# A change to a kernel

A Trainium2 kernel in Tile. Each change is traced through the code before it is run; then its result is given, and at the end why.

## The inputs

From the reference program:

~~~python
D_MODEL = 1024
BATCH = 1
SEQ = 256
DEPTH = 1
CHUNK = 64
Q_BLOCK = 128
EPS = 1e-6
FOX_HEADS = 4
FOX_DIM = 128
GDN_HEADS = 4
GDN_DK = 128
GDN_DV = 128
GDN_CONV = 4
SB_HEADS = 4
SB_DIM = 128
MEM_TOKENS = 256
MEM_HEADS = 4
MEM_DIM = 128
D_FF = 2816
FFN_CONV = 3
N_BRANCH = 3
FOX_W = FOX_HEADS * FOX_DIM
GDN_KW = GDN_HEADS * GDN_DK
GDN_VW = GDN_HEADS * GDN_DV
SB_W = SB_HEADS * SB_DIM
MEM_W = MEM_HEADS * MEM_DIM
IN_SPLITS = (
    FOX_W, FOX_W, FOX_W, FOX_HEADS,
    GDN_KW, GDN_KW, GDN_VW, GDN_HEADS, GDN_HEADS, GDN_VW,
    SB_W, SB_W, SB_W,
    N_BRANCH * D_MODEL,
)
N_IN = sum(IN_SPLITS)
RET_WIDTH = D_MODEL // 2
RET_HEADS = 4
RET_HEAD_DIM = RET_WIDTH // RET_HEADS
CONV_WIDTH = D_MODEL - RET_WIDTH
CONV_GROUPS = 8
CONV_K = 3
MIX_WIDTH = RET_WIDTH + CONV_WIDTH
IN_COLS = 4 * RET_WIDTH + 3 * CONV_WIDTH
CHUNK_2 = 128
ROPE_BASE = 10000.0
N_GROUPS = 8
EXPERTS_PER_GROUP = 8
N_EXPERTS = N_GROUPS * EXPERTS_PER_GROUP
TOP_K = 2
MOE_BLOCK = 128
def setup_inputs(seed=0):
    out = dict(first_inputs(seed))
    for name, value in second_inputs(seed + 1).items():
        if name != "x":
            out[name + "_2"] = value
    return out
def setup_inputs(seed=0):
    import zlib
    import numpy as np
    out = dict(_drawn_inputs(seed))
    spreads = {}
    factors = {'fox_qnorm': 5.192,
     'fox_knorm': 7.632,
     'gdn_onorm': 3.56,
     'gate_bias': 8.0,
     'norm_xq': 8.0,
     'norm_mem': 8.0,
     'mq_norm': 8.0,
     'mk_norm': 8.0,
     'ffn_conv_b': 4.565,
     'ret_gn_w_2': 5.577,
     'norm2_w_2': 3.207,
     'router_g_b_2': 8.0,
     'router_e_b_2': 8.0,
     'final_norm_w_2': 2.845}
    for name, (base, spread) in spreads.items():
        noise = np.random.default_rng([zlib.crc32(name.encode()), seed]).standard_normal(out[name].shape)
        drawn = base * np.exp(spread * noise) if base else spread * noise
        out[name] = __import__('jax').numpy.asarray(drawn.astype(out[name].dtype))
    for name, factor in factors.items():
        out[name] = (out[name] * factor).astype(out[name].dtype)
    return out
~~~

## The kernel

This version passes the check below. Parts that the changes do not touch are left out, as marked.

~~~python
import math
from contextlib import ExitStack
import numpy as np
import concourse.bass as bass
import concourse.tile as tile
from concourse import mybir
from concourse._compat import with_exitstack
F32 = mybir.dt.float32
F32R = mybir.dt.float32r
I32 = mybir.dt.int32
BF16 = mybir.dt.bfloat16
AF = mybir.ActivationFunctionType
# ... lines 13 to 16 left out
P = 128
T = 256
D = 1024
NE = 64
CAP = 32
# ... lines 22 to 124 left out
class _Sched:
# ... lines 126 to 146 left out
    def step(self, g):
        prev, e0, end0 = self.cur, self.emitted, self.end
# ... lines 149 to 155 left out
        if self.emitted > e0:
            g.ready = max(g.ready, self.end + 0.15)
        done = self.emitted > e0 or not alive
# ... lines 159 to 185 left out
    def wait(self, name, n=1):
# ... lines 187 to 195 left out
        self.tiles, self.per = tiles, per
# ... lines 197 to 209 left out
def kernel_body(ctx: ExitStack, tc: tile.TileContext, I: dict, out: bass.AP):
    nc = tc.nc
    sc = _Sched()
    ACT, DVE, POOL = _Engine(sc, "ACT", nc.scalar), _Engine(sc, "DVE", nc.vector), _Engine(sc, "POOL", nc.gpsimd)
    PE, SP = nc.tensor, nc.sync
    spawn, run, drain, done, wait, banks, STALL = sc.spawn, sc.run, sc.drain, sc.done, sc.wait, sc.banks, sc.STALL
# ... lines 216 to 218 left out
    def bank(tag, counted=True):
        if counted:
            sc.live[tag] += 1
            assert sc.live[tag] <= sc.cap[tag], tag
        return psum.tile([P, 512], F32, name="pb" + tag, tag=tag, bufs=sc.cap[tag])
# ... lines 224 to 228 left out
        if DBG is not None and name in DBG:
            SP.dma_start(DBG[name], ap)
    def mm(o, l, r, start, stop):
        PE.matmul(o, l, r, start=start, stop=stop, skip_group_check=True)
        n = 1
        for d in r.shape[1:]:
            n *= d
        if r.dtype == F32R:
            sc.charge("PE", 0.00042 * n + 0.008 if n >= 256 else 0.21)
        else:
            sc.charge("PE", max(0.1, 0.00167 * n + 0.01))
# ... lines 240 to 246 left out
    one = keep.tile([P, 1], F32, name="one")
# ... lines 248 to 253 left out
    def copy(o, i, **k):
        ACT.activation(o, i, AF.Copy, **k)
# ... lines 256 to 259 left out
    def split(hi, lo, src):
        copy(hi, src)
# ... lines 262 to 267 left out
    def load_x(c):
        s = slice(c * 256, (c + 1) * 256)
# ... lines 270 to 286 left out
    def warm(n):
        pb = bank("mm", False)
        for _ in range(n):
            nc.tensor.matmul(pb, wk, wk[:, None, :].to_broadcast([P, 4, P]), start=True, stop=True, skip_group_check=True)
# ... lines 291 to 293 left out
    def add_ring(pool, n, name, at=0):
# ... lines 295 to 302 left out
    def add_chunk(w, r0, nr, c0, ncol, mode):
        specs.append((w[r0:r0 + nr, c0:c0 + ncol].rearrange("(k p) n -> p k n", p=P), nr // P, ncol, mode))
    hi_q, lo_q, pieces = {}, {}, {}
    st = {"hi": 0, "lo": 0, "pos": 0, "raw": None}
    between = {}
    def emit_hi():
        n = st["hi"]
        ap, a, b, mode = specs[n // 2]
        if n % 2 == 0:
# ... lines 312 to 319 left out
            for f in between.pop(n // 2, []):
# ... lines 321 to 327 left out
        copy(hi, src)
# ... lines 329 to 400 left out
    small = ctx.enter_context(tc.tile_pool(name="small", bufs=1, side="right"))
# ... lines 402 to 405 left out
    between[1] = [lambda: SP.dma_start(wsm, I["wsm"].rearrange("(k p) n -> p k n", p=P)),
                  lambda: SP.dma_start(cst3[:, P:], I["cst3"][:, P:]),
                  lambda: SP.dma_start(rb, I["rb"].to_broadcast([P, NRB]))]
    between[3] = [lambda: SP.dma_start(cst1, I["cst1"])]
# ... lines 410 to 428 left out
    def xt_steps(src, c, X, gname, ss):
# ... lines 430 to 438 left out
        for d, k in enumerate(ks):
            if len(X.parts) == 1:
                DVE.tensor_scalar(X[0][:, k], pb[:, d * T:(d + 1) * T], pvc(gname, k), None, op0=ALU.mult)
            else:
                copy(X[0][:, k], pb[:, d * T:(d + 1) * T], scale=pvc(gname, k))
# ... lines 444 to 452 left out
    def rsqrt_ops(t, dst, src, scale):
        a, y, q = t[:, 0], t[:, 1], t[:, 2]
        DVE.tensor_scalar(a, src, scale, EPS, op0=ALU.mult, op1=ALU.add)
        E = POOL
        DVE.tensor_scalar(q.bitcast(I32), a.bitcast(I32), 1, None, op0=ALU.arith_shift_right)
        E.tensor_scalar(y.bitcast(I32), q.bitcast(I32), -1.0, float(0x5f3759df), op0=ALU.mult, op1=ALU.add)
        E.tensor_scalar(a, a, -0.5, None, op0=ALU.mult)
        for r in range(3):
# ... lines 461 to 463 left out
            E.tensor_mul(dst if r == 2 else y, q, y)
    def rsqrt_cols(t, dst, src, scale, cols):
        def each(f):
            for c in cols:
                f(*(v[:, c:c + 1] for v in (t[:, 0], t[:, 1], t[:, 2], dst, src)))
# ... lines 469 to 476 left out
    def rsqrt_steps(dst, src, scale, n):
        t = small.tile([P, 3, n], F32, name="rsq", tag="rsq%d" % n, bufs=4)
        rsqrt_ops(t, dst, src, scale)
        sc.lag(2.0)
        yield
    def rstd_steps(stt, name):
        ss, rstd, rstdB = stt
        s = small.tile([P, 2], F32, name="ssum", tag="ssum", bufs=2)
        DVE.tensor_reduce(s, ss, axis=AX.X, op=ALU.add)
        yield from rsqrt_steps(rstd, s, 1.0 / D, 2)
        yield
        if rstdB is not None:
            yield from banks(1)
            pb = bank("fg")
            for i in range(2):
                mm(pb[:, i * P:(i + 1) * P], rstd[:, i:i + 1].to_broadcast([P, P]), ident, True, True)
            yield
            copy(rstdB, pb[:, :T])
# ... lines 495 to 502 left out
    def b2(rb_, n=2):
        return rb_[:, None, :].to_broadcast([P, n, T])
# ... lines 505 to 511 left out
    def tm_piece(pb, W, X, k0, K, first, last):
        while X.ready < k0 + K:
            yield STALL
        for i in range(2):
            for k in range(K):
                s = slice(i * P, (i + 1) * P)
# ... lines 518 to 557 left out
    warm(10)
# ... lines 559 to 595 left out
    def norm_steps(items, inv, name):
# ... lines 597 to 599 left out
        yield from norm_sums([x for x, _, _ in items], pb)
# ... lines 601 to 604 left out
        for t, (x, gain, f) in enumerate(items):
            for p in range(2):
                yield from banks(1)
                pb = bank("fg")
                for q in range(4):
                    c = 8 * t + 4 * p + q
                    mm(pb[:, q * P:(q + 1) * P], r[:, c:c + 1].to_broadcast([P, P]), ident, True, True)
# ... lines 612 to 619 left out
        DVE.tensor_scalar(pvc(n, 0, w), pvc(n, 0, w), 0.5, None, op0=ALU.mult)
# ... lines 621 to 623 left out
    def post_fm(name, c, pb):
        yield from wait("rstd0")
        if name != "gt":
            yield from fmt(name, [P, 4, T])
            dst = t_[name][:, 2 * c:2 * c + 2, :]
        src = r2(pb)
        if name in ("fq", "fk", "sk"):
            DVE.tensor_mul(dst, src, b2(rstdB))
            free("mm")
        elif name == "sq":
            DVE.scalar_tensor_tensor(dst, src, SC, b2(rstdB), op0=ALU.mult, op1=ALU.mult)
            free("mm")
        elif name == "gz":
            yield from banks(1, "s2")
            y = s2([P, 2, T], "zt")
            DVE.scalar_tensor_tensor(dst, src, 0.5, b2(rstdB), op0=ALU.mult, op1=ALU.mult)
            free("mm")
            yield
            act(y, dst, AF.Tanh)
            yield
            DVE.scalar_tensor_tensor(dst, y, 1.0, dst, op0=ALU.add, op1=ALU.mult)
            free("s2")
        elif name in ("gq", "gk", "gv"):
# ... lines 647 to 655 left out
            for d in range(2):
                copy(y[:, d], pad[:, d, 3:], scale=pvc("gdn_conv", 3 * 12 + ct + d))
# ... lines 658 to 665 left out
            act(dst, y, AF.Tanh)
            yield
            DVE.scalar_tensor_tensor(dst, dst, 1.0, y, op0=ALU.add, op1=ALU.mult)
# ... lines 669 to 680 left out
    def post_tm(name, c, pb):
        yield from wait("rstd0")
        yield from fmt(name, [P, 2, 512])
        dst = t_[name]
        for i in range(2):
            copy(dst[:, i, c * 256:(c + 1) * 256], pb[:, i * T:(i + 1) * T], scale=rstd[:, i:i + 1])
# ... lines 687 to 690 left out
    def smalls():
# ... lines 692 to 714 left out
        def rbb(n):
            return rb[:, None, RB[n]:RB[n] + 4].to_broadcast([P, 2, 4])
# ... lines 717 to 727 left out
        DVE.tensor_scalar(bt, bt, 1.0, None, op0=ALU.add)
# ... lines 729 to 731 left out
        DVE.scalar_tensor_tensor(lf[:, :, 4:8], lf[:, :, 4:8], -1.0, ea[:, None, :].to_broadcast([P, 2, 4]),
# ... lines 733 to 736 left out
    def blocks(o, l, r, q0, q1):
        for q in range(q0, q1):
            for a in range(2):
                s = slice(a * 64, a * 64 + 64)
                mm(o[s, q * 64:(q + 1) * 64], l[s, q], r[s, q] if len(r.shape) == 3 else r[s], True, True)
    def gdn():
# ... lines 743 to 749 left out
        DVE.tensor_mul(rG, c1("triL")[:, None, :].to_broadcast([P, 8, 64]), g8[:, :, None].to_broadcast([P, 8, 64]))
# ... lines 751 to 765 left out
        DVE.tensor_sub(nd, r2(pg, 8), gcs[:, 0:8, None].to_broadcast([P, 8, 64]))
        free("fg", "fg")
        dT, dC = g2("dT"), nd
        DVE.tensor_add(dT, nd, c1("dmT")[:, None, :].to_broadcast([P, 8, 64]))
        DVE.tensor_sub(dC, c1("dm")[:, None, :].to_broadcast([P, 8, 64]), nd)
# ... lines 771 to 780 left out
        DVE.tensor_mul(dC, dC, be8[:, :, None].to_broadcast([P, 8, 64]))
# ... lines 782 to 788 left out
        for r, p in ((ck, pk), (cq, pq)):
            for i in range(2):
                for h in range(4):
                    for a in range(2):
                        s = slice(i * P + a * 64, i * P + a * 64 + 64)
                        c = slice((i * 4 + h) * 64, (i * 4 + h + 1) * 64)
# ... lines 795 to 800 left out
        eyeb = c1("eye")[:, None, :].to_broadcast([P, 8, 64])
        L1 = g2("Lm")
        DVE.tensor_mul(L1, L, c1("M1")[:, None, :].to_broadcast([P, 8, 64]))
# ... lines 804 to 808 left out
        def lm(b):
            m = g2("Lm")
            POOL.tensor_mul(m, L, c1("M%d" % b)[:, None, :].to_broadcast([P, 8, 64]))
# ... lines 812 to 819 left out
        copy(rs(U), pb)
        free("fg")
        yield
        for b in (2, 4, 8, 16, 32):
# ... lines 824 to 832 left out
            copy(V[:, 4:8], r2(pb, 8)[:, 4:8])
# ... lines 834 to 860 left out
        for i in range(2):
            for h in range(4):
                for a in range(2):
                    s = slice(a * 64, a * 64 + 64)
# ... lines 865 to 867 left out
        for a in range(2):
            copy(wT[:, a].rearrange("p a b -> p (a b)"), pw[a])
        free("fg", "fg")
        yield
        for i in range(2):
            yield from banks(1)
            pb = bank("fg")
            for h in range(4):
                for a in range(2):
                    s = slice(a * 64, a * 64 + 64)
                    mm(pb[s, h * P:(h + 1) * P], U[s, i * 4 + h], vb[s, i, h * P:(h + 1) * P], True, True)
            yield
            copy(u[:, i], pb)
# ... lines 881 to 885 left out
        for n in range(4):
            i, a = divmod(n, 2)
            s = slice(a * 64, a * 64 + 64)
# ... lines 889 to 918 left out
            if n < 3:
                Sn = g2("St").rearrange("p a b -> p (a b)").rearrange("p (a b) -> p a b", a=4)
                if n:
                    DVE.tensor_mul(Sn, Sp, et[:, 16 + n * 4:20 + n * 4, None].to_broadcast([P, 4, P]))
# ... lines 923 to 931 left out
    def gdn_qg():
# ... lines 933 to 939 left out
        for i in range(2):
            yield from banks(2, "s2")
            rQ = s2([P, 4, P], "rQ")
            DVE.tensor_mul(rQ, c1("triB")[:, None, :].to_broadcast([P, 4, P]),
                           glog[:, i, 4:8, None].to_broadcast([P, 4, P]))
# ... lines 945 to 958 left out
        for i in range(2):
            for what in "kv":
# ... lines 961 to 966 left out
                for d, w in ((kbg, "be"), (ktl, "et")) if what == "k" else ((vb, "beta"),):
                    DVE.tensor_mul(r2(d[:, i], 4), r2(pb, 4), sm[w][:, i * 4:i * 4 + 4, None].to_broadcast([P, 4, P]))
# ... lines 969 to 976 left out
    def gdn_out(i, po):
# ... lines 978 to 984 left out
        on = sq
        DVE.tensor_mul(on, r2(po, 4), r[:, 1, :, None].to_broadcast([P, 4, P]))
# ... lines 987 to 1005 left out
    def softmax_tail(Sb, hs, nk, vt, y, qs, scale=None, vwait=None):
# ... lines 1007 to 1009 left out
        for pb, hh in Sb:
            n = len(hh)
            DVE.tensor_reduce(mx[:, hh[0]:hh[0] + n], r2(pb[:, :n * N], n), axis=AX.X, op=ALU.max, negate=True)
# ... lines 1013 to 1018 left out
        for pb, hh in Sb:
            yield from banks(1, "s2")
            pt = s2([P, len(hh), N], "pexp")
            for q, h in enumerate(hh):
# ... lines 1023 to 1025 left out
            Pb.append((pt, hh))
            yield
        DVE.reciprocal(sm[:, hs[0]:hs[0] + len(hs)], sm[:, hs[0]:hs[0] + len(hs)])
        for pt, hh in Pb:
            DVE.tensor_mul(pt, pt, sm[:, hh[0]:hh[0] + len(hh), None].to_broadcast([P, len(hh), N]))
# ... lines 1031 to 1034 left out
        per = 512 // (n * P)
        for k0 in range(0, nk, per):
# ... lines 1037 to 1039 left out
            for kt in range(k0, k0 + m):
                for pt, hh in Pb:
                    for q, h in enumerate(hh):
# ... lines 1043 to 1049 left out
            if k0 == 0:
                copy(rs(t), pb[:, :m * n * P])
# ... lines 1052 to 1075 left out
    def fox(i):
        lf, fq, fk = t_["logf"], t_["fq"], t_["fk"]
        N = (i + 1) * P
        per = 512 // N
# ... lines 1080 to 1082 left out
        for pb, hh in Sb:
            for q, h in enumerate(hh):
# ... lines 1085 to 1087 left out
                mm(o, lf[:, 0, h:h + 1].to_broadcast([P, P]), cst1[:, oT:oT + N], False, False)
                if i == 1:
                    mm(o[:, P:], lf[:, 1, h:h + 1].to_broadcast([P, P]), c1("ntri"), False, False)
                mm(o[:, i * P:], identr, mfoxr, False, True)
                yield
        yield from softmax_tail(Sb, [0, 1, 2, 3], i + 1, lambda: t_["fv"], "ya", slice(i * P, (i + 1) * P),
# ... lines 1094 to 1166 left out
    def bg_a1():
        for n, (name, c, mode) in enumerate(order):
# ... lines 1169 to 1171 left out
            if n == 5:
                copy(identr, c1("ident"))
                copy(mfoxr, c1("mfox"))
                copy(msbr, c1("msb"))
            if n == 2:
                for x in range(2):
                    wsmr.append(small.tile([P, 8, 12], F32R, name="wsm%d" % x))
                copy(wsmr[0], wsm)
# ... lines 1180 to 1197 left out
    def post_mix(b, n, ct, pb):
# ... lines 1199 to 1206 left out
        DVE.scalar_tensor_tensor(t, g, 1.0, r2(pb), op0=ALU.add, op1=ALU.mult)
# ... lines 1208 to 1216 left out
        for d in range(2):
            k = ct + d
            copy(mixT[0][:, k], m[:, d], scale=0.5)
# ... lines 1220 to 1310 left out
    def post_mv(c, pb):
        for i in range(2):
            copy(mv[:, i, c * 256:(c + 1) * 256], pb[:, i * T:(i + 1) * T], scale=stm[1][:, i:i + 1])
# ... lines 1314 to 1345 left out
    def cross_tail(c, i, pb):
        hs = [2 * c, 2 * c + 1]
        yield from softmax_tail([(pb, hs)], hs, 2, lambda: mv, ym, slice(i * P, (i + 1) * P),
# ... lines 1349 to 1401 left out
    def post_up(f, pbs):
        yield from wait("rstd2")
        ap2 = pools["ap2"]
        ys = []
# ... lines 1406 to 1413 left out
        for w in range(2):
# ... lines 1415 to 1419 left out
            ys.append(y)
# ... lines 1421 to 1426 left out
        act(ys[0], ys[0], AF.Silu)
        yield
        DVE.tensor_mul(ys[0], ys[0], ys[1])
# ... lines 1430 to 1432 left out
        yield from split(gh, gl, ys[0])
# ... lines 1434 to 1437 left out
    def down_part(f, kk, hf, W):
        gh, gl = gx[f]
        c = slice(hf * 512, hf * 512 + 512)
        for i in range(2):
            s = slice(i * P, (i + 1) * P)
            mm3(accs[2 * i + hf], (gh[:, kk, s], gl[:, kk, s]), (W[0][:, 0, c], W[1][:, 0, c]), f == 0 and kk == 0,
                f == NF - 1 and kk == 1)
    def ffn_end(hf):
        c = slice(hf * 512, hf * 512 + 512)
        for i in range(2):
            DVE.tensor_add(xres[:, i, c], xres[:, i, c], accs[2 * i + hf])
            free("fg")
        for q in range(2):
            spawn(xt_steps(xres, 2 * hf + q, X3[0], "norm1_w_2", st3[0]))
    X3 = [None]
    st3 = new_stats("n1")
    def bg_ffn():
        to_ffn()
        for f in range(NF + 2):
# ... lines 1457 to 1479 left out
            if f > 1:
# ... lines 1481 to 1486 left out
                if f < NF + 1:
                    for kk in range(2):
                        W = get_piece()
                        for hf in range(2):
                            down_part(f - 2, kk, hf, W)
                            yield
                else:
                    W = [get_piece(), get_piece(1)]
                    for hf in range(2):
                        for kk in range(2):
                            down_part(f - 2, kk, hf, W[kk])
                            yield
                        ffn_end(hf)
# ... lines 1500 to 1539 left out
    def post_m2(name, c, pb):
        src = r2(pb)
        yield from wait("tables")
        if name in ("q", "k"):
            s = SC if name == "q" else 1.0
            dst = rt[name][:, 2 * c:2 * c + 2]
            t = w2([P, 2, T], "rot")
            for o in (0, 64):
                i = 64 - o
                DVE.scalar_tensor_tensor(t[o:o + 64], src[i:i + 64], s,
                                         rt["sr"][i:i + 64, None, :].to_broadcast([64, 2, T]), op0=ALU.mult, op1=ALU.mult)
            DVE.scalar_tensor_tensor(dst, src, s, b2(rt["cr"]), op0=ALU.mult, op1=ALU.mult)
            free("mm")
            DVE.tensor_add(dst, dst, t)
# ... lines 1554 to 1562 left out
        elif name == "u":
# ... lines 1564 to 1570 left out
            for d in range(2):
                copy(y[:, d], pad[:, d, 2:], scale=pvc("conv_w_2", 8 + 2 * c + d))
# ... lines 1573 to 1591 left out
    def retention():
# ... lines 1593 to 1604 left out
        for h in range(4):
            copy(kdt[:, h], pk[:, h * P:(h + 1) * P], scale=c2("kd")[:, h:h + 1])
# ... lines 1607 to 1624 left out
        copy(rs(stt), pk)
        free("fg")
        yield
        for n in range(2):
            yield from banks(1)
            po = bank("fg")
            for h in range(4):
                c = slice(h * P, (h + 1) * P)
# ... lines 1633 to 1637 left out
    def ret_out(n, po):
# ... lines 1639 to 1643 left out
        DVE.tensor_sub(oc, o3, m[:, 0, :, None].to_broadcast([P, 4, P]))
# ... lines 1645 to 1652 left out
        DVE.tensor_mul(oc, oc, m[:, 2, :, None].to_broadcast([P, 4, P]))
# ... lines 1654 to 1665 left out
        DVE.tensor_mul(y, r2(pb, 4), pv[:, PV["ret_gn_w_2"]:PV["ret_gn_w_2"] + 4, None].to_broadcast([P, 4, P]))
# ... lines 1667 to 1669 left out
        yield
        done("ret")
        if sc.fin["ret"] == 2:
            xrc.mark(0)
            xrc.mark(2)
    def bg_m2():
        to_m2()
        for n, (name, c) in enumerate(M2):
            yield from banks(1, "mm")
            pb = bank("mm")
            for h in range(2):
                yield from need(X3, 4 * h + 4 if name in M2TM else 8)
                W = get_piece()
                if name in M2TM:
                    yield from tm_piece(pb, W, X3, 4 * h, 4, h == 0, h == 1)
                else:
                    yield from fm_piece(pb[:, h * T:(h + 1) * T], W, X3, 8)
                if h == 1:
                    spawn(post_m2(name, c, pb))
                yield
    run(bg_m2())
    x4 = {}
    class X4T:
        def __getitem__(self, idx):
            k = idx[1]
            if k not in x4:
                x4[k] = small.tile([P, T], F32, name="x4T", tag="rstdB", bufs=2)
            return x4[k]
    X4 = _X([X4T()], 0)
    st4 = new_stats("n2", False)
    while xrc.ready < 8:
        sc.force()
    pools["a3"].close()
    mp = ctx.enter_context(tc.tile_pool(name="mp", bufs=1))
    wrt = mp.tile([P, 8, 72], F32, name="wrt")
    nc.gpsimd.dma_start(wrt, I["wrt"].rearrange("(k p) n -> p k n", p=P))
    stri, onesb = mp.tile([P, P], BF16, name="strib"), mp.tile([P, P], BF16, name="onesb")
    POOL.tensor_copy(stri, c3("stri"))
    POOL.tensor_copy(onesb, ones)
    add_ring(ctx.enter_context(tc.tile_pool(name="rawD", bufs=1)), 1, "rd", 13)
    ring[13 + 1:13 + 1] = [(xpool, "xh"), (xpool, "xl")]
    plg = []
    def post_o2(c, pb):
        s = slice(c * 256, (c + 1) * 256)
        DVE.tensor_add(xres[:, :, s], xres[:, :, s], r2(pb))
        free("mm")
        yield
        if c:
            yield from wait("lg", 4 * c)
        yield from xt_steps(xres, c, X4, "norm2_w_2", st4[0])
        yield
        if not plg:
            yield from banks(1)
            plg.append(bank("fg"))
        for k in (2 * c, 2 * c + 1):
            for i in range(2):
                mm(plg[0][:, i * 72:(i + 1) * 72], x4[k][:, i * P:(i + 1) * P], wrt[:, k], sc.fin.get("lg", 0) == 0, False)
                done("lg")
    def bg_o2():
        for c in range(4):
            yield from chunk_tm(xrc, lambda pb: post_o2(c, pb))
    run(bg_o2())
    drain()
    dump("x4", xres)
    wg, wu, wd = I["w_gate_2"][0], I["w_up_2"][0], I["w_down_2"][0]
    chunks = {}
    nload = [0]
    seq = []
    for e in range(NE + 1):
        seq += [(e, r) for r in range(4) if e < NE] + [(e - 1, r) for r in (4, 5) if e > 0]
    def load_chunks(upto):
        while nload[0] < min(upto, 6 * NE):
            e, r = seq[nload[0]]
            if r < 4:
                src = (wg, wu)[r % 2][e].rearrange("(p k) n -> p k n", p=P)[:, (r // 2) * 4:(r // 2) * 4 + 4, :]
                t = ring_tile([P, 4, 512])
            else:
                src = wd[e, (r - 4) * 256:(r - 3) * 256, :].rearrange("(k p) n -> p k n", p=P)
                t = ring_tile([P, 2, D])
            SP.dma_start(t, src)
# ... lines 1750 to 1756 stand in the diff
    load_chunks(len(ring))
    rsd = mp.tile([P, 2], F32, name="rsd")
    s_ = mp.tile([P, 2], F32, name="s4s")
    DVE.tensor_reduce(s_, st4[0], axis=AX.X, op=ALU.add)
    rsqrt_cols(mp.tile([P, 3, 2], F32, name="rsdt"), rsd, s_, 1.0 / D, (0, 1))
    table(AF.Exp)
    pb = plg[0]
    def mt(shape, name):
        return mp.tile(shape, F32, name="r_" + name)
    lg = mt([P, 2, 72], "lg")
    for i in range(2):
        DVE.scalar_tensor_tensor(lg[:, i], pb[:, i * 72:(i + 1) * 72], rsd[:, i:i + 1],
                                 rb[:, RB["router_g_b_2"]:RB["router_g_b_2"] + 72], op0=ALU.mult, op1=ALU.add)
    free("fg")
    s8 = [P, 2, 8]
    def bc8(t):
        return t[:, :, None].to_broadcast(s8)
    prio = c3("prio")
    def first_max(dst, v, name):
        m, q, pm = mt([P, 2], name + "m"), mt(s8, name + "q"), mt([P, 2], name + "p")
        DVE.tensor_reduce(m, v, axis=AX.X, op=ALU.max)
        for i in range(2):
            DVE.scalar_tensor_tensor(q[:, i], v[:, i], m[:, i:i + 1], prio, op0=ALU.is_equal, op1=ALU.mult)
        DVE.tensor_reduce(pm, q, axis=AX.X, op=ALU.max)
        DVE.tensor_tensor(dst, q, bc8(pm), op=ALU.is_equal)
        return m
    gsel = mt(s8, "gsel")
    gm = first_max(gsel, lg[:, :, 0:8], "g")
    em, el = mt([P, 2, 8, 8], "em"), mt(s8, "el")
    DVE.tensor_mul(em, lg[:, :, 8:72].rearrange("p i (g e) -> p i g e", g=8),
                   gsel[:, :, :, None].to_broadcast([P, 2, 8, 8]))
    DVE.tensor_reduce(el, em.rearrange("p i g e -> p i e g"), axis=AX.X, op=ALU.add)
    o1, o2, el2 = mt(s8, "o1"), mt(s8, "o2"), mt(s8, "el2")
    m1 = first_max(o1, el, "t1")
    DVE.scalar_tensor_tensor(el2, o1, -3.0e38, el, op0=ALU.mult, op1=ALU.add)
    m2 = first_max(o2, el2, "t2")
    m8 = mt(s8, "m8")
    DVE.tensor_add(m8, o1, o2)
    M = mp.tile([P, 2, 8, 8], BF16, name="M")
    DVE.tensor_mul(M, gsel[:, :, :, None].to_broadcast([P, 2, 8, 8]), m8[:, :, None, :].to_broadcast([P, 2, 8, 8]))
    M64 = M.rearrange("p i g e -> p i (g e)")
    pr = bank("mm", False)
    mm(pr[:, 0:64], stri, M64[:, 0], True, True)
    mm(pr[:, 64:128], onesb, M64[:, 0], False, False)
    mm(pr[:, 64:128], stri, M64[:, 1], False, True)
    mm(pr[:, 128:192], onesb, M64[:, 0], False, False)
    mm(pr[:, 128:192], onesb, M64[:, 1], False, True)
    gp, ep, gz, ez = mt(s8, "gp"), mt(s8, "ep"), mt([P, 2], "gz"), mt([P, 2], "ez")
    DVE.tensor_sub(gp, lg[:, :, 0:8], bc8(gm))
    DVE.tensor_sub(ep, el, bc8(m1))
    act(gp, gp, AF.Exp)
    act(ep, ep, AF.Exp)
    table(AF.Silu)
    R1 = mt([P, 2, 64], "R1")
    DVE.scalar_tensor_tensor(R1, pr[:, 0:128].rearrange("p (i e) -> p i e", i=2), 1.0, M64, op0=ALU.add, op1=ALU.mult)
    def gates():
        DVE.tensor_reduce(gz, gp, axis=AX.X, op=ALU.add)
        DVE.tensor_reduce(ez, ep, axis=AX.X, op=ALU.add)
        DVE.reciprocal(gz, gz)
        DVE.reciprocal(ez, ez)
        DVE.tensor_mul(ep, ep, bc8(ez))
        g8, den = mt(s8, "g8"), mt([P, 2], "den")
        DVE.tensor_mul(g8, ep, m8)
        DVE.tensor_reduce(den, g8, axis=AX.X, op=ALU.add)
        DVE.reciprocal(den, den)
        DVE.tensor_mul(den, den, gz)
        DVE.tensor_mul(g8, g8, bc8(den))
        DVE.tensor_mul(G.rearrange("p i (g e) -> p i g e", g=8), gsel[:, :, :, None].to_broadcast([P, 2, 8, 8]),
                       g8[:, :, None, :].to_broadcast([P, 2, 8, 8]))
        DVE.scalar_tensor_tensor(Gov, R1, CAP + 0.5, G, op0=ALU.is_gt, op1=ALU.mult)
        DVE.tensor_reduce(cm, pr[:, 128:192], axis=AX.X, op=ALU.max)
        DVE.tensor_scalar(nov, cm, CAP + 0.5, float(NE), op0=ALU.is_gt, op1=ALU.mult)
    G, Gov, cm = mt([P, 2, 64], "G"), mt([P, 2, 64], "Gov"), mt([P, 1], "cm")
    nov = mp.tile([P, 1], I32, name="nov")
    mb = ctx.enter_context(tc.tile_pool(name="mb", bufs=1, side="right"))
    NR = len(ring)
    io = c3("io")
# ... lines 1834 to 1845 stand in the diff
            pb = bank("mm", False)
            for k in range(4):
                for i in range(2):
                    mm(pb[:, k * P:(k + 1) * P], xk[:, i, :, kh * 4 + k], oh[:, i].rearrange("p e s -> p (e s)"),
                       i == 0, i == 1)
# ... lines 1851 to 1860 stand in the diff
        S = small.tile([P, T], F32, name="Se", tag="sqj", bufs=2)
        ACT.copy(S, pb[:, :T])
        return S
    def overflow():
        n = nc.values_load(nov[0:1, 0:1], min_val=0, max_val=NE,
                           skip_runtime_bounds_check_because="it is 0 or the number of experts")
        tT, ab, wt_ = ring_tile([P, 8, T]), ring_tile([P, 2, 8, P]), ring_tile([P, 2, D])
        a, b, w = ab[:, 0], ab[:, 1], wt_[:, 0]
        dg = small.tile([P, 2, P], F32, name="dg", tag="rstdB", bufs=2)
        for i in range(2):
            DVE.tensor_scalar(dg[:, i], ident, rsd[:, i:i + 1], None, op0=ALU.mult)
        with tc.For_i(0, n) as ei:
            gc = small.tile([P, 2, 1], F32, name="ov_g", tag="ssum", bufs=2)
            DVE.tensor_copy(gc, Gov[:, :, bass.ds(ei, 1)])
            for k in range(8):
                pb = bank("mm", False)
                for i in range(2):
                    mm(pb[:, i * P:(i + 1) * P], xk[:, i, :, k], dg[:, i], True, True)
                DVE.tensor_scalar(tT[:, k], pb[:, 0:T], pvc("norm2p", k), None, op0=ALU.mult)
            for f in range(4):
                c = slice(f * P, (f + 1) * P)
                SP.dma_start(a, wg[bass.ds(ei, 1)].rearrange("o (p k) n -> p (o k) n", p=P)[:, :, c])
                SP.dma_start(b, wu[bass.ds(ei, 1)].rearrange("o (p k) n -> p (o k) n", p=P)[:, :, c])
                SP.dma_start(w, wd[bass.ds(ei, 1), c, :].rearrange("o p n -> p (o n)"))
                pb = bank("mm", False)
                for x, wt in enumerate((a, b)):
                    for k in range(8):
                        mm(pb[:, x * T:(x + 1) * T], wt[:, k], tT[:, k], k == 0, k == 7)
                hh = mb.tile([P, T], F32, name="ov_h", tag="hh", bufs=2)
                ACT.activation(hh, pb[:, 0:T], AF.Silu)
                DVE.tensor_mul(hh, hh, pb[:, T:])
                for i in range(2):
                    for hf in range(2):
                        po = bank("mm", False)
                        mm(po, hh[:, i * P:(i + 1) * P], w[:, hf * 512:(hf + 1) * 512], True, True)
                        t = wt_[:, 1, hf * 512:(hf + 1) * 512]
                        DVE.tensor_scalar(t, po, gc[:, i], None, op0=ALU.mult)
                        DVE.tensor_add(Y[2 * i + hf], Y[2 * i + hf], t)
    def gate_up(e):
        xt = xg[e // 4]
        ck_ = [chunks.pop((e, r)) for r in range(4)]
        gu = bank("mm", False)
        es = slice((e % 4) * CAP, (e % 4 + 1) * CAP)
        for k in range(8):
            for q in range(4):
                w = ck_[(k // 4) * 2 + q // 2]
                mm(gu[q * 32:(q + 1) * 32, 0:256], xt[:, k, es], w[:, k % 4, (q % 2) * 256:(q % 2) * 256 + 256],
                   k == 0, k == 7)
        h = mb.tile([P, 256], F32, name="hh", tag="hh", bufs=2)
        act(h[64:], gu[0:64, 0:256], AF.Silu)
        DVE.tensor_mul(h[64:], h[64:], gu[64:, 0:256])
        return h
    def turn(h):
        pt = bank("fg", False)
        for c in range(2):
            tr(pt[:, c * 64:(c + 1) * 64], h[64:, c * P:(c + 1) * P], ident[64:, 64:])
# ... lines 1917 to 1949 stand in the diff
        if 0 < e < NE - 1:
            down(e - 1, gT)
# ... lines 1952 to 1958 stand in the diff
                    mm(Y[2 * i + hf], ident, xres[:, i, hf * 512:(hf + 1) * 512], True, False)
        if e == NE - 2:
# ... lines 1961 to 1977 stand in the diff
    DVE.tensor_reduce(fr[:, 0], fs, axis=AX.X, op=ALU.add)
    rsqrt_cols(ft, fr[:, 1], fr[:, 0], 1.0 / D, (0, 1))
    for i in range(2):
        for hf in range(2):
            s = slice(hf * 512, (hf + 1) * 512)
            if hf:
                DVE.tensor_scalar(xout[:, i, s], xout[:, i, s], fr[:, 1, i:i + 1], None, op0=ALU.mult)
            else:
                copy(xout[:, i, s], xout[:, i, s], scale=fr[:, 1, i:i + 1])
            SP.dma_start(out[0, i * P:(i + 1) * P, s], xout[:, i, s])
def prepare(inputs):
    a = {k: np.ascontiguousarray(np.asarray(v)) for k, v in inputs.items()}
    pvv = np.concatenate([a[n].reshape(-1, 128) for n, _ in PV_ITEMS], 0).T
    arrays = {"pv": np.concatenate([pvv, a["norm2_w_2"].reshape(128, 8)], 1),
              "rb": np.concatenate([a[n].reshape(1, -1) for n, _ in RB_ITEMS], 1),
              "wsm": np.ascontiguousarray(np.concatenate([a["w_in"][0][:, O_FF:O_FF + 4], a["w_in"][0][:, O_GB:O_GB + 4],
                                                          a["w_in"][0][:, O_GA:O_GA + 4]], 1)),
              "wrt": np.ascontiguousarray(np.concatenate([a["router_g_w_2"][0],
                                                          a["router_e_w_2"][0].transpose(1, 0, 2).reshape(D, 64)], 1)),
              "cst1": C1V, "cst2": C2V, "cst3": C3V}
    for n in ("x", "mem", "w_in", "w_oa", "w_ob", "w_oc", "w_out", "w_mq", "w_mkv", "w_mo", "w_up", "w_down", "w_in_2",
              "w_o_2", "w_gate_2", "w_up_2", "w_down_2"):
        arrays[n] = a[n]
    arrays["fnw"] = a["final_norm_w_2"].reshape(1, D)
    return arrays
def kernel(**inputs):
    import concourse.bacc as _bacc
    import concourse.tile as _tile
    from concourse.bass_utils import run_bass_kernel_spmd as _run
    nc = _bacc.Bacc("TRN2", target_bir_lowering=False, num_devices=1)
    arrays = prepare(inputs)
    aps = {n: nc.dram_tensor(f"in_{n}_dram", v.shape, mybir.dt.from_np(v.dtype), kind="ExternalInput").ap()
           for n, v in arrays.items()}
    o = nc.dram_tensor("out_0_dram", (1, T, D), F32, kind="ExternalOutput").ap()
    with _tile.TileContext(nc) as tc:
        kernel_body(tc, aps, o)
    r = _run(nc, [{f"in_{n}_dram": v for n, v in arrays.items()}], core_ids=[0])
    return r.results[0]["out_0_dram"]
~~~

## The check

Each version is built for the chip and then run in the instruction-level simulator with its race detector on. The run must end, and the outputs must be finite and agree with the reference within bounds. A version can fail by a data race, a semaphore race, a deadlock, NaN or inf, wrong values, a read of memory that it has not written, or a refusal by the build. The simulator fills memory that was never written with NaN and refuses most reads of bytes that still belong to an earlier tile. Tile gives a tile its slot at its first write; tiles of one tag take their slots in the order in which the code first writes them, while other ready work may be reordered; a deadlock over slots is found when the kernel is built. The race detector takes semaphore waits and drains, with what follows from them, as order. Queue order serves between TensorE's matmuls and transposes, except in the row-tile case below; on another engine it does not order a compute instruction's write after an earlier compute instruction's read, whatever the distance. It also counts as data races, when nothing orders them, two engines on one PSUM bank and 32-partition quadrant, reads included; two matmuls from different row tiles of one tiling mode into one bank and quadrant; and two Pool instructions in which different Q7 cores both read or both write the same 16 partitions, the cores being counted from each operand's start partition. A wait on an engine's compute instruction covers its earlier compute instructions. Most reads of SBUF or PSUM bytes last written under another tensor's name are refused, padding included.

## Change 1, to the kernel above

~~~diff
--- before.py
+++ after.py
@@ -1750,7 +1750,7 @@
             chunks[e, r] = t
             nload[0] += 1
     load_chunks(len(ring))
-    warm(27)
+    warm(31)
     wsp.close()
     rawE = ctx.enter_context(tc.tile_pool(name="rawE", bufs=1))
     add_ring(rawE, 5, "re")
@@ -1834,12 +1834,14 @@
     Y = [bank("fg", False) for q in range(4)]
     xg = {}
     xk = xres.rearrange("q i (p k) -> q i p k", k=8)
-    def onehot(dst, q4):
+    def each4(v, e0, n):
+        return v[:, :, e0:e0 + n, None].to_broadcast([P, 2, 4, CAP])
+    def onehot(dst, e0, n=4):
         DVE.tensor_tensor(dst, io.rearrange("p (e s) -> p e s", e=4)[:, None].to_broadcast([P, 2, 4, CAP]),
-                          R1[:, :, q4 * 4:q4 * 4 + 4, None].to_broadcast([P, 2, 4, CAP]), op=ALU.is_equal)
+                          each4(R1, e0, n), op=ALU.is_equal)
     def gather(q4):
         oh = mb.tile([P, 2, 4, CAP], F32, name="oh", tag="oh", bufs=1)
-        onehot(oh, q4)
+        onehot(oh, 4 * q4)
         DVE.tensor_mul(oh, oh, rsd[:, :, None, None].to_broadcast([P, 2, 4, CAP]))
         xt = xg[q4] = mb.tile([P, 8, P], F32, name="xt", tag="xt", bufs=1)
         for kh in range(2):
@@ -1851,10 +1853,10 @@
             DVE.tensor_mul(xt[:, kh * 4:kh * 4 + 4], r2(pb, 4),
                            pvc("norm2p", kh * 4, 4)[:, :, None].to_broadcast([P, 4, P]))
             yield
-    def weights_of(q4):
+    def weights_of(e0, n=4):
         S4 = small.tile([P, 2, 4, CAP], F32, name="S4", tag="rstdB", bufs=2)
-        onehot(S4, q4)
-        DVE.tensor_mul(S4, S4, G[:, :, q4 * 4:q4 * 4 + 4, None].to_broadcast([P, 2, 4, CAP]))
+        onehot(S4, e0, n)
+        DVE.tensor_mul(S4, S4, each4(G, e0, n))
         pb = bank("mm", False)
         for i in range(2):
             tr(pb[:, i * P:(i + 1) * P], S4[:, i].rearrange("p e s -> p (e s)"), ident)
@@ -1917,33 +1919,38 @@
         gT = mb.tile([P, 2, 64], F32, name="gT", tag="gT", bufs=2)
         DVE.tensor_copy(rs(gT), pt[:, 0:P])
         return gT
-    def down(e, gT, between=None):
-        dn = bank("fg" if between else "mm", False)
+    def down(e, gT):
+        dn = bank("mm", False)
         for hf in range(2):
-            if hf and between:
-                between()
             w = chunks.pop((e, 4 + hf))
             for c in range(2):
                 for q in range(4):
                     mm(dn[q * 32:(q + 1) * 32, 0:256], gT[:, c, hf * 32:(hf + 1) * 32],
                        w[:, c, q * 256:(q + 1) * 256], hf == 0 and c == 0, hf == 1 and c == 1)
+            if hf == 0 and e == NE - 1:
+                warm(0)
+        if e == NE - 1:
+            y = mb.tile([P, 256], F32, name="yl", tag="hh", bufs=2)
+            ACT.copy(y[:, 0:P], dn[:, 0:P])
+            DVE.tensor_copy(y[:, P:], dn[:, P:256])
+            return y
         if e % 4 == 0:
             ys[e // 4] = mb.tile([P, D], F32, name="ye", tag="ye", bufs=1)
         y = ys[e // 4][(e % 4) * CAP:(e % 4 + 1) * CAP]
         for q in range(4):
             (DVE.tensor_copy if q % 2 else ACT.copy)(y[:, q * 256:(q + 1) * 256], dn[q * 32:(q + 1) * 32, 0:256])
-    def combine_one(q4, S, i, hf):
-        mm(Y[2 * i + hf], S[:, i * P:(i + 1) * P], ys[q4][:, hf * 512:(hf + 1) * 512], False, q4 == NE // 4 - 1)
-    def combine(q4, S):
+    def combine(q4, S, n=P):
         for i in range(2):
             for hf in range(2):
-                combine_one(q4, S, i, hf)
+                mm(Y[2 * i + hf], S[0:n, i * P:(i + 1) * P], ys[q4][0:n, hf * 512:(hf + 1) * 512], False, False)
     for _ in gather(0):
         pass
     gates()
     ys, gT = {}, None
     for e in range(NE):
         load_chunks(4 * e + 2 * max(0, e - 1) + NR)
+        if e == NE - 1:
+            overflow()
         h = gate_up(e)
         nxt = gather(e // 4 + 1) if e % 4 == 3 and e < NE - 1 else iter(())
         next(nxt, None)
@@ -1952,7 +1959,7 @@
         next(nxt, None)
         gT, g0 = turn(h), gT
         if e % 4 == 1:
-            S = weights_of(e // 4)
+            S = weights_of(e - 1)
         if e == 3:
             for i in range(2):
                 for hf in range(2):
@@ -1961,17 +1968,21 @@
             fin = ring_tile([P, 2, D])
             nc.gpsimd.dma_start(fin[:, 0], I["fnw"].to_broadcast([P, D]))
         if e == NE - 1:
+            Sl = weights_of(e, 1)
             xout = ring_tile([P, 2, D])
             down(e - 1, g0)
-            down(e, gT, overflow)
+            combine(e // 4, Sq, 3 * CAP)
+            yl = down(e, gT)
         if e % 4 == 0 and e > 0:
             combine(e // 4 - 1, Sq)
-        if e % 4 == 3:
+        if e % 4 == 2:
             Sq = S
     fs, fr, ft = mt([P, 2, 2], "fs"), mt([P, 2, 2], "fr"), mt([P, 3, 2], "ft")
     for i in range(2):
+        for q in range(4):
+            c = slice(q * 32, (q + 1) * 32)
+            mm(Y[2 * i + q // 2][:, (q % 2) * 256:(q % 2) * 256 + 256], Sl[c, i * P:(i + 1) * P], yl[c], False, True)
         for hf in range(2):
-            combine_one(NE // 4 - 1, Sq, i, hf)
             s = slice(hf * 512, (hf + 1) * 512)
             ACT.activation(fin[:, 1, s], Y[2 * i + hf], AF.Square, accum_out=fs[:, i, hf:hf + 1])
             DVE.tensor_mul(xout[:, i, s], Y[2 * i + hf], fin[:, 0, s])
~~~

### Trace

1. The hunks, in order.
- `warm(27)` becomes `warm(31)`: four more matmuls into one "mm" bank.
- `each4` is new; `onehot` takes `e0, n`. It touches `R1`, `io`, `oh`, `S4`.
- `gather` calls `onehot(oh, 4 * q4)`.
- `weights_of(e0, n=4)`: `S4` (tag "rstdB", bufs=2), an "mm" bank, `S` (tag "sqj", bufs=2).
- `down` loses `between`; `dn` is always "mm". For e = 63 it adds `warm(0)` and a tile `yl` (tag "hh", bufs=2), written by an ACT copy and a DVE copy out of `dn`.
- `combine` takes `n` rows; `combine_one` is removed; `stop` is always False.
- `overflow()` moves to the top of trip e = 63.
- `weights_of(e - 1)` at `e % 4 == 1`.
- Trip 63 adds `Sl = weights_of(e, 1)`, `combine(15, Sq, 96)` and `yl = down(e, gT)`; `Sq = S` moves to `e % 4 == 2`.
- The tail adds four matmuls per `i` into `Y`, with K = 32, from `Sl[c]` and `yl[c]`.

2. `warm(31)`: every matmul has `start=True, stop=True` into one bank, from one engine at one tile position. Nothing reads the result, so only time changes.

3. Indices. `gather(q4)` passes `4 * q4`, so the slice is `4*q4:4*q4+4` as before. `weights_of(e - 1)` at e = 1, 29, 61 gives e0 = 0, 28, 60, equal to `4 * (e // 4)`. With `e0 = 63, n = 1` the view is `R1[:, :, 63:64, None]`, shape [128, 2, 1, 1], broadcast to [128, 2, 4, 32]; index 63 lies inside 64 columns. The body of `to_broadcast` is not printed. How `io` is built is left out too: if it holds the slot number per expert block, `Sl` carries expert 63's slot weights four times, on partitions 0-31, 32-63, 64-95 and 96-127.

4. `Sq` lifetime. Is `Sq` right when combined? `S` for group 0 is made at e = 1, saved at e = 2, used by `combine(0, Sq)` at e = 4. The next `S` is made at e = 5 and saved at e = 6, after that use. Group 14: made at 57, saved at 58, used at 60. Group 15: made at 61, saved at 62, used inside trip 63, which needs the earlier save. Tag "sqj" has two slots: at e = 63 the live tiles are S(61) and `Sl`; S(57) was last read at e = 60. Two tiles fit two slots.

5. `combine(15, Sq, 3 * CAP)` reads `ys[15][0:96]`. `down(60)` runs at e = 61 and allocates `ys[15]`, writing rows 0-31; `down(61)` at e = 62 writes rows 32-63; `down(e - 1, g0)` at e = 63 writes rows 64-95, one line above the combine. Rows 96-127 are never written and `0:n` keeps them unread. Both operands start at partition 0 with K = 96.

6. The moved `overflow()`. Its inputs: `nov` and `Gov` come from `gates()`; `Y` is seeded at e = 3 by `mm(Y[...], ident, xres..., True, False)`. The DVE add into `Y` leaves the written-bits set, so later matmuls without `start` still accumulate. Its three ring tiles now come after `load_chunks(4*63 + 2*62 + NR)`, that is 376 + NR, capped at 384, while chunks (63, 0..3), (62, 4..5) and (63, 4..5) are unread: 8 slots, plus `fin`, plus three. `ring_tile` and the value of NR are left out, so whether a ring slot written inside the loop block waits on a reader placed after it cannot be formed from the printed lines. The "mm" banks: `dn` of trip 62 is fully copied out before the block, and no "mm" tile stays live across it.

7. `warm(0)` calls `bank("mm", False)` and runs `range(0)`: the tile is never written and so never takes a slot. How the builder treats a tile with no access is not printed.

8. Tag "hh": `h` of trip 63 is last read by the transposes in `turn(h)`; `yl` is written later. `h` of trip 62 was released after its `turn`. At most two are live, matching `bufs=2`.

9. The two copies for e = 63:
`ACT.copy(y[:, 0:P], dn[:, 0:P])`
`DVE.tensor_copy(y[:, P:], dn[:, P:256])`
`dn` is one [128, 512] fp32 tile, one 2 KiB bank. Both read all four quadrants of it, at disjoint columns. Do two engines meet on one bank and quadrant? The Trainium skill, "PSUM — Partial Sum Buffer", states that a ScalarE read beside a VectorE read collides even at disjoint columns. Tile, however, serializes any same-bank pair of two engines within one tensor, and both reads name the tensor `dn`. One copy therefore gets a semaphore wait on the other; this suspicion closes. All 128 partitions and columns 0-255 of `dn` were written by the 16 matmuls above, and `yl` is written in full.

10. The tail matmuls, i = 0:
- q = 0: `Y[0][:, 0:256]`, operands on partitions 0-31.
- q = 1: `Y[0][:, 256:512]`, operands on partitions 32-63.
- q = 2: `Y[1][:, 0:256]`, operands on partitions 64-95.
- q = 3: `Y[1][:, 256:512]`, operands on partitions 96-127.
For i = 1 the same four go to `Y[2]` and `Y[3]`. The values fit: `yl[q*32:(q+1)*32]` holds output columns q·256 to q·256+255 of expert 63, and the destination is bank `q // 2`, column `(q % 2) * 256`. The flags fit too: `start` is False onto set bits.

11. Are q = 0 and q = 1 ordered? The Trainium skill, "TensorE: Matmul & The Clock Gate", states that the row tile follows the SBUF start partition of the operands, and that K = 32 matmuls in distinct row groups run concurrently. So q = 0 is row tile 0 and q = 1 is row tile 32, both 32 rows by 128 columns, one tiling mode. Both write bank `Y[0]` on all 128 partitions, so all four quadrants are shared. The PSUM page of the Trainium skill says different row tiles may not write one bank at the same time and that software must synchronize them. Tile gives two TensorE instructions queue order only, and queue order does not serve across row tiles. The two are adjacent in the `for q` loop, with no line between them that adds a wait. The first waits on the copies into `yl`, the second needs nothing from the first's completion. The pair is unordered on every schedule, as are q = 2 with q = 3 in `Y[1]` and both pairs of i = 1.

12. Do other tiled matmuls share the fault? In `down` and `gate_up` the operands start at partition 0 and only the output quadrant moves, which is column tiling into disjoint quadrants. The later `ACT.activation` and `DVE.tensor_mul` on `Y[2 * i + hf]` are a cross-engine pair within one tensor, which Tile serializes.

13. Weighing. The certain fault is step 11: two row tiles writing one bank and quadrant with queue order alone. The ring pressure of step 6 and the untouched tile of step 7 would be met earlier, at build time, but rest on lines left out and are only possible. Values look consistent. The forecast is that the build succeeds and the race detector reports the q = 0 and q = 1 matmuls into `Y[0]` as a data race.

Verdict before the run: it fails with a data race (chance of passing: 10 in 100).

### Result

The version failed with a data race.

~~~text
PsumBankConflict: PSUM bank conflict (core 0): PE WRITE(pbfg_8333) and the earlier PE WRITE(pbfg_8333) both use PSUM bank 3, partitions 0-31, and nothing orders them: the earlier instruction is PE instruction #9014 and engine PE is only synchronized with PE instructions through #9013. PSUM collision: two Tensor Engine matmuls from different row tiles (stationary operands at SBUF partitions 0 and 32, tiling mode 32x128) write the same PSUM bank quadrant (partitions 0-127 and 0-127) without ordering. The PE array runs different row tiles of one tiling mode concurrently; on trn2 this is NRT error 1004 (PSUM_COLLISION) at 4 or more fp32 columns per matmul and silently wrong sums at 1-2 columns.
Prior Instruction I-13872 :  PE Matmult wait:S[DVE_49]>=1171 out=[dt.float32@pbfg_8333_set:[[512, 128], [1, 256]]] in=[dt.float32@yl_13866_set:[[256, 32], [1, 256]], dt.float32@Se_13820_set:[[256, 32], [1, 128]]] start_tensor_calc=False stop_tensor_calc=True tile_size=(32, 128) tile_position=(0, 0) 
Current Instruction I-13873 :  PE Matmult out=[dt.float32@pbfg_8333_set+256:[[512, 128], [1, 256]]] in=[dt.float32@yl_13866_set+8192:[[256, 32], [1, 256]], dt.float32@Se_13820_set+8192:[[256, 32], [1, 128]]] start_tensor_calc=False stop_tensor_calc=True tile_size=(32, 128) tile_position=(32, 0)  update:S[PE_49]+=2
~~~

## Trying a fix

Step 11 found this: PE #9014, row tile 0, and I-13873, row tile 32, both write pbfg_8333, that is Y[0]. `Y[2 * i + q // 2]` sets it off. A repair must give each Y bank one row tile; two 512-column blocks of `dn` do so and keep two copies.

~~~diff
--- before.py
+++ after.py
@@ -1922,16 +1922,17 @@
     def down(e, gT):
         dn = bank("mm", False)
+        wid = 512 if e == NE - 1 else 256
         for hf in range(2):
             w = chunks.pop((e, 4 + hf))
             for c in range(2):
-                for q in range(4):
-                    mm(dn[q * 32:(q + 1) * 32, 0:256], gT[:, c, hf * 32:(hf + 1) * 32],
-                       w[:, c, q * 256:(q + 1) * 256], hf == 0 and c == 0, hf == 1 and c == 1)
+                for q in range(D // wid):
+                    mm(dn[q * 32:(q + 1) * 32, 0:wid], gT[:, c, hf * 32:(hf + 1) * 32],
+                       w[:, c, q * wid:(q + 1) * wid], hf == 0 and c == 0, hf == 1 and c == 1)
             if hf == 0 and e == NE - 1:
                 warm(0)
         if e == NE - 1:
-            y = mb.tile([P, 256], F32, name="yl", tag="hh", bufs=2)
-            ACT.copy(y[:, 0:P], dn[:, 0:P])
-            DVE.tensor_copy(y[:, P:], dn[:, P:256])
+            y = mb.tile([P, 512], F32, name="yl", tag="ye", bufs=1)
+            ACT.copy(y[0:64, 0:256], dn[0:64, 0:256])
+            DVE.tensor_copy(y[0:64, 256:512], dn[0:64, 256:512])
             return y
         if e % 4 == 0:
@@ -1980,7 +1981,7 @@
     fs, fr, ft = mt([P, 2, 2], "fs"), mt([P, 2, 2], "fr"), mt([P, 3, 2], "ft")
     for i in range(2):
-        for q in range(4):
+        for q in range(2):
             c = slice(q * 32, (q + 1) * 32)
-            mm(Y[2 * i + q // 2][:, (q % 2) * 256:(q % 2) * 256 + 256], Sl[c, i * P:(i + 1) * P], yl[c], False, True)
+            mm(Y[2 * i + q], Sl[c, i * P:(i + 1) * P], yl[c], False, True)
         for hf in range(2):
             s = slice(hf * 512, (hf + 1) * 512)
~~~

Row tile 0 now writes only Y[0] and Y[2], row tile 32 only Y[1] and Y[3]. The new `dn` block fills one bank with 512 columns, in two disjoint quadrants. `yl` takes 2 KiB per partition in the 4 KiB "ye" slot, whose last reader, `combine` of group 15, comes earlier, so no space is added and no slot deadlock arises. A fault later in the tail, or wrong values, may have been hidden; both seem unlikely. Chance of passing: 86 in 100.

The patched version passed the check.

The run confirms the patched layout in the simulator; it was not run on a chip. The patch cures the fault. "Row tile 0 now writes only Y[0] and Y[2]" speaks of the 32-row tiles of the tail: `combine`, with 96 rows from partition 0, also writes all four banks, but not as a 32-row tile. "A repair must give each Y bank one row tile" is too strict, since a wait between the row tiles would order them too. Given up: `down` of expert 63 uses two column tiles instead of four, and `yl` waits for the reads of `ys[15]`. The printed lines show no other place to mend.

## Why change 1 failed

The deciding rule stands in the message and on the PSUM page cited in step 11: different row tiles of one tiling mode may not write one bank and quadrant at once, and software must order them. Before the change, `combine_one` took all 128 rows of `S` and `ys`, so every such matmul had the same row tile and queue order served. A chip would be harmed: at 256 columns, message and skill page agree on error 1004.

The trace in hindsight. Step 11 decided it, naming the row tiles at partitions 0 and 32, the shared bank and the missing wait. The counts of step 6, 376 and 8 slots plus `fin` plus three, recount as right.

Steps 3, 6 and 7 rested on left-out lines. The runs reached the tail, so the build accepted the ring use and `warm(0)`. Step 9's copies out of `dn` precede the tail and drew no report. The patched version keeps `weights_of(e, 1)` and passed, which supports step 3 for partitions 0-31 and 32-63. The four-block values of step 10 were never compared, since the patched version uses two blocks of 512 columns.

To carry over. When a change splits a matmul into pieces of K = 32 or K = 64 whose operands start at different SBUF partitions, list the PSUM bank and quadrants of each piece. Two row tiles of one tiling mode on one bank and quadrant need an order between them, such as a semaphore wait, or separate PSUM tiles, even at disjoint columns.
